# A change to a kernel

A Trainium2 kernel in Tile. Each change is traced through the code before it is run; then its result is given, and at the end why.

## The inputs

From the reference program:

~~~python
D_MODEL = 1024
BATCH = 1
SEQ = 1024
DEPTH = 1
GRID_W = 64
CTX_LEN = 256
RET_HEADS = 8
RET_QK_DIM = 64
RET_V_DIM = 128
RET_QK_WIDTH = RET_HEADS * RET_QK_DIM
RET_V_WIDTH = RET_HEADS * RET_V_DIM
CHUNK = 128
ROPE_BASE = 10000.0
FOURIER_GROUPS = 4
FOURIER_GROUP_DIM = 128
FOURIER_WIDTH = FOURIER_GROUPS * FOURIER_GROUP_DIM
Q_OFF = 0
K_OFF = Q_OFF + RET_QK_WIDTH
V_OFF = K_OFF + RET_QK_WIDTH
G_OFF = V_OFF + RET_V_WIDTH
F_OFF = G_OFF + RET_V_WIDTH
IN_COLS = F_OFF + FOURIER_WIDTH
N_BRANCHES = 2
FFN_DIM = 2816
CONV_W = 3
N_MOD = 6
EPS = 1e-6
kernel_name = "hybrid_retention_fourier_convffn_dit_block"
_drawn_inputs = setup_inputs
def setup_inputs(seed: int = 0) -> dict:
    key = jax.random.key(seed)
    ks = jax.random.split(key, 24)
    def nrm(k, shape, scale):
        return jax.random.normal(k, shape, jnp.float32) * scale
    d = D_MODEL
    base_decay = jnp.log(-jnp.log1p(-(2.0 ** (-5.0 - jnp.arange(RET_HEADS, dtype=jnp.float32)))))
    return {
        "x": nrm(ks[0], (BATCH, SEQ, d), 1.0),
        "c": nrm(ks[1], (BATCH, d), 1.0),
        "ctx": nrm(ks[2], (BATCH, CTX_LEN, d), 1.0),
        "c_ctx": nrm(ks[3], (d,), 1.0),
        "w_mod": nrm(ks[4], (DEPTH, d, N_MOD * d), 0.5 * d ** -0.5),
        "b_mod": nrm(ks[5], (DEPTH, N_MOD * d), 0.01),
        "norm1_w": 1.0 + nrm(ks[6], (DEPTH, d), 0.05),
        "w_in": nrm(ks[7], (DEPTH, d, IN_COLS), d ** -0.5),
        "ret_decay_f": base_decay[None] + nrm(ks[8], (DEPTH, RET_HEADS), 0.1),
        "ret_decay_b": base_decay[None] + nrm(ks[9], (DEPTH, RET_HEADS), 0.1),
        "w_ret_out": nrm(ks[10], (DEPTH, RET_V_WIDTH, d), RET_V_WIDTH ** -0.5),
        "w_four_out": nrm(ks[11], (DEPTH, FOURIER_WIDTH, d), FOURIER_WIDTH ** -0.5),
        "w_branch_gate": nrm(ks[12], (DEPTH, d, N_BRANCHES * d), d ** -0.5),
        "b_branch_gate": nrm(ks[13], (DEPTH, N_BRANCHES * d), 0.01),
        "w_out": nrm(ks[14], (DEPTH, d, d), d ** -0.5),
        "norm2_w": 1.0 + nrm(ks[15], (DEPTH, d), 0.05),
        "w_up": nrm(ks[16], (DEPTH, d, 2 * FFN_DIM), d ** -0.5),
        "conv_w": nrm(ks[17], (DEPTH, CONV_W, 2 * FFN_DIM), CONV_W ** -0.5),
        "conv_b": nrm(ks[18], (DEPTH, 2 * FFN_DIM), 0.01),
        "w_down": nrm(ks[19], (DEPTH, FFN_DIM, d), FFN_DIM ** -0.5),
        "final_norm_w": 1.0 + nrm(ks[20], (d,), 0.05),
    }
def setup_inputs(seed=0):
    import zlib
    import numpy as np
    out = dict(_drawn_inputs(seed))
    spreads = {}
    factors = {'b_mod': 4.894, 'norm1_w': 4.289, 'b_branch_gate': 33.104, 'norm2_w': 3.36, 'conv_b': 8.0}
    for name, (base, spread) in spreads.items():
        noise = np.random.default_rng([zlib.crc32(name.encode()), seed]).standard_normal(out[name].shape)
        drawn = base * np.exp(spread * noise) if base else spread * noise
        out[name] = __import__('jax').numpy.asarray(drawn.astype(out[name].dtype))
    for name, factor in factors.items():
        out[name] = (out[name] * factor).astype(out[name].dtype)
    return out
~~~

## The kernel

This version passes the check below.

~~~python
from contextlib import ExitStack
import concourse.bass as bass
import concourse.tile as tile
from concourse import mybir
from concourse.masks import make_identity
from concourse._compat import with_exitstack
F32 = mybir.dt.float32
F32R = mybir.dt.float32r
I32 = mybir.dt.int32
AF = mybir.ActivationFunctionType
ALU = mybir.AluOpType
PSUM = bass.MemoryType.PSUM
DRAM = bass.MemoryType.DRAM
P = 128
D = 1024
L = 1024
LC = 256
KD = D // P
NT = L // P
H = 8
QK = 64
FF = 2816
NF = FF // P
EPS = 1e-6
GRID_W = 64
T4 = 16
WPRI = 0
ONACT = (1, 1, 0)
MODS = (2, 2, 2, 2)
ONPOOL = (3,5)
SPLIT_U = ((1, 0),)
LOG2E = 1.4426950408889634
MAGIC = 12582912.0
LN2_HI = -0.693359375
LN2_LO = 2.12194440e-4
EXP_C = [1.0, 0.5, 1.0 / 6, 1.0 / 24, 1.0 / 120, 1.0 / 720, 1.0 / 5040]
@with_exitstack
def tile_block(ctx: ExitStack, tc: tile.TileContext, a: dict, out: bass.AP):
    nc = tc.nc
    V, S, T, G = nc.vector, nc.scalar, nc.tensor, nc.gpsimd
    dma = nc.sync.dma_start
    def tt(out, in0, in1, op):
        V.tensor_tensor(out=out, in0=in0, in1=in1, op=op)
    def tsc(out, in0, s1, op0, s2=None, op1=None):
        if op1 is None:
            V.tensor_scalar(out=out, in0=in0, scalar1=s1, scalar2=None, op0=op0)
        else:
            V.tensor_scalar(out=out, in0=in0, scalar1=s1, scalar2=s2, op0=op0, op1=op1)
    def stt(out, in0, s, in1, op0, op1):
        V.scalar_tensor_tensor(out=out, in0=in0, scalar=s, in1=in1, op0=op0, op1=op1)
    ADD, SUB, MUL = ALU.add, ALU.subtract, ALU.mult
    const = ctx.enter_context(tc.tile_pool(name="const", bufs=1))
    wp = ctx.enter_context(tc.tile_pool(name="wp", bufs=2))
    ap = ctx.enter_context(tc.tile_pool(name="ap", bufs=4))
    dr = ctx.enter_context(tc.tile_pool(name="dr", bufs=1, space=DRAM))
    ident = const.tile([P, P], F32, name="ident")
    make_identity(nc, ident)
    silrow = const.tile([P, D], F32, name="silrow")
    modc = const.tile([P, 4, KD], F32, name="modc")
    sel = const.tile([P, 2], F32, name="sel")
    bmodc = const.tile([P, 6, KD], F32, name="bmodc")
    norms = const.tile([P, 2, KD], F32, name="norms")
    a1 = const.tile([P, KD, 2], F32, name="a1")
    b1 = const.tile([P, KD, 2], F32, name="b1")
    a2 = const.tile([P, KD], F32, name="a2")
    b2 = modc[:, 2, :]
    bbg = const.tile([P, 16], F32, name="bbg")
    convw = const.tile([P, 2 * NF, 3], F32, name="convw")
    convb = const.tile([P, 2 * NF], F32, name="convb")
    mhalf = const.tile([P, 4], F32, name="mhalf")
    epsc = const.tile([P, 1], F32, name="epsc")
    ycx = silrow[:, :LC]
    ones = const.tile([P, 256], F32, name="ones")
    V.memset(mhalf, -0.5)
    V.memset(epsc, EPS)
    r_d = dr.tile([H, P, L], F32, name="r_d")
    sr_d = dr.tile([KD, P, L], F32, name="sr_d")
    t_d = dr.tile([KD, P, L], F32, name="t_d")
    g_d = [dr.tile([1, L], F32, name=f"g_d{i}") for i in range(2)]
    def split(hi, lo, src):
        S.copy(hi, src)
        tt(lo, src, hi.bitcast(F32), SUB)
    def wload(w, i, name, scale=None, pool=None):
        hi, lo = ((pool or wp).tile([P, 2048], F32R, tag=f"w{n}", name=f"{name}{i}{n}") for n in ("hi", "lo"))
        for s in range(2):
            raw = wp.tile([P, 1024], F32, tag="wraw", bufs=3, name=f"{name}{i}r{s}")
            dma(raw, w[i, s])
            if scale is not None:
                tt(raw, raw, scale, MUL)
            c = slice(s * 1024, s * 1024 + 1024)
            with tc.high_priority(offset=WPRI):
                split(hi[:, c], lo[:, c], raw)
        return hi, lo
    def wload_k(w, i, name, k=KD, scale=None, pool=None):
        return view(wload(w, i, name, scale, pool), "p (k n) -> p k n", k=k)
    def mm3(o, l, r, first, last):
        T.matmul(o, l[0], r[0], start=first, stop=False)
        T.matmul(o, l[0], r[1], start=False, stop=False)
        T.matmul(o, l[1], r[0], start=False, stop=last)
    def view(w, rest, **kw):
        return tuple(t.rearrange(rest, **kw) for t in w)
    def pick(w, *idx):
        return tuple(t[idx] for t in w)
    ALL = slice(None)
    def blk(i, n=P):
        return slice(i * n, i * n + n)
    pr = [ctx.enter_context(tc.tile_pool(name="pr0", bufs=2, space=PSUM))]
    kps = ctx.enter_context(ExitStack())
    kp = kps.enter_context(tc.tile_pool(name="kp", bufs=1, space=PSUM))
    rcount = [0]
    def mmt(name):
        return pm[0].tile([P, 1024], F32, tag="mm", name=name)
    pm = []
    def rt(name):
        rcount[0] += 1
        return pr[rcount[0] % len(pr)].tile([P, 512], F32, tag="r", name=name)
    def mod_cols(pool, sil, w, j):
        ps = rt(f"m1_{j}p")
        for s in range(2):
            raw = pool.tile([P, 1024], F32, tag="mraw", bufs=8, name=f"m1_{j}r{s}")
            dma(raw, w[j, s])
            for q in range(4):
                T.matmul(ps[32 * q:32 * q + 32, :256], sil[:, 4 * s + q, :], raw[:, blk(q, 256)],
                         start=(s == 0), stop=(s == 1), tile_position=(0, 32 * q))
        rows = pool.tile([P, 256], F32, tag="mrows", bufs=2, name=f"m1_{j}rows")
        S.copy(rows, ps[:, :256])
        pc = ps[:, 256:260]
        for b in range(2):
            T.matmul(pc[:, 2 * b:2 * b + 2], rows[:, blk(b)], sel, start=True, stop=True)
        tsc(a1[:, j, :], pc[:, 0:2], bmodc[:, 0, j:j + 1], ADD, 1.0, ADD)
        tsc(a1[:, j, :], a1[:, j, :], norms[:, 0, j:j + 1], MUL)
        tsc(b1[:, j, :], pc[:, 2:4], bmodc[:, 1, j:j + 1], ADD)
    def mod_dot(i):
        raw = wp.tile([P, 1024], F32, tag="wraw", bufs=3, name=f"mt{i}")
        dma(raw, a["wmT"][i])
        q, j = divmod(i, KD)
        acc = const.tile([P, 2], F32, tag="modh", bufs=2, name=f"mh{i}")
        for h in range(2):
            c = blk(h, 512)
            V.scalar_tensor_tensor(out=raw[:, c], in0=raw[:, c], scalar=1.0, in1=silrow[:, c], op0=MUL, op1=MUL,
                                   accum_out=acc[:, h:h + 1])
        stt(modc[:, q, j:j + 1], acc[:, 0:1], acc[:, 1:2], bmodc[:, 2 + q, j:j + 1], ADD, ADD)
        if j == KD - 1:
            if q == 1:
                stt(a2, modc[:, 1, :], 1.0, norms[:, 1, :], ADD, MUL)
            elif q != 2:
                ps = rt(f"gt{q}")
                T.transpose(out=ps[0:KD, 0:P], in_=modc[:, q, :], identity=ident)
                row = const.tile([KD, P], F32, tag="grow", name=f"gr{q}")
                S.copy(row, ps[0:KD, 0:P])
                dma(g_d[q // 3].rearrange("a (k p) -> (a k) p", p=P), row)
    def t2(pool, name, n=512, dt=F32, tag="t2"):
        return pool.tile([P, 512], dt, tag=tag, bufs=T2[tag], name=name)[:, :n]
    def expo(dst, x, pool, n, shift, lim):
        t1, tr, ti = (t2(pool, f"e{c}", n, dt, "t2b") for c, dt in (("k", F32), ("r", F32), ("i", I32)))
        tsc(x, x, -lim, ALU.max, 88.0, ALU.min)
        tsc(t1, x, LOG2E, MUL, MAGIC, ADD)
        tsc(t1, t1, -MAGIC, ADD)
        stt(tr, t1, LN2_HI, x, MUL, ADD)
        stt(tr, t1, LN2_LO, tr, MUL, ADD)
        tsc(ti, t1, 127.0 + shift, ADD)
        V.tensor_single_scalar(ti, ti, 23, op=ALU.logical_shift_left)
        tsc(t1, tr, EXP_C[6], MUL)
        for c in EXP_C[5::-1]:
            stt(t1, t1, c, tr, ADD, MUL)
        stt(dst, t1, 1.0, ti.bitcast(F32), ADD, MUL)
    def rstd_bc(pool, slices, n, name, y=None):
        ps = rt(f"ss{name}")
        for k in range(KD):
            sq = t2(pool, f"sq{name}{k}", n)
            q = 32 * (k % 4)
            S.activation(sq, slices[k], AF.Square)
            T.matmul(ps[q:q + 32, :n], ones[:, 0:32], sq, start=(k < 4), stop=(k >= 4), tile_position=(0, q))
        part = t2(pool, f"pt{name}", n)
        S.copy(part, ps[:, :n])
        T.matmul(ps[:, :n], ones[:, 128:256], part, start=True, stop=True)
        if y is None:
            y = pool.tile([P, 512], F32, tag="tab", bufs=3, name=f"y{name}")[:, :n]
        u, v = (t2(pool, f"{c}{name}", n) for c in "uv")
        S.activation(y, ps[:, :n], AF.Abs_reciprocal_sqrt, bias=epsc, scale=1.0 / D)
        tsc(v, ps[:, :n], 1.0 / D, MUL, EPS, ADD)
        tt(u, y, y, MUL)
        tt(u, u, v, MUL)
        tsc(u, u, -0.5, MUL, 1.5, ADD)
        tt(y, y, u, MUL)
        return y
    def h_slice(src, y, hi, lo, k, col, on_act):
        m, b = a1[:, k, col:col + 1], b1[:, k, col:col + 1]
        if on_act:
            tt(src, src, y, MUL)
            S.activation(src, src, AF.Identity, bias=b, scale=m)
            split(hi, lo, src)
        else:
            stt(src, src, m, y, MUL, MUL)
            S.activation(hi, src, AF.Identity, bias=b)
            stt(lo, src, b, hi.bitcast(F32), ADD, SUB)
    hT = [tuple(ap.tile([P, KD, 512], F32R, tag="A", name=f"h{t}{n}") for n in "hl") for t in range(2)]
    T2 = {"t2": 5}
    with tc.tile_pool(name="sp", bufs=1) as sp:
        xh = [sp.tile([P, KD, 512], F32, name=f"xh{t}") for t in range(2)]
        ccs = sp.tile([P, KD, 2], F32, name="ccs")
        sil = sp.tile([P, KD, 32], F32, name="sil")
        V.memset(sil, 0.0)
        dma(ccs, a["cc"])
        S.activation(sil[:, :, 0:2], ccs, AF.Silu)
        V.memset(ones[:, 0:128], 1.0)
        V.memset(ones[:, 128:256], 1.0 / 32)
        w0 = [None] * KD
        groups = [(0, slice(0, 256), (0, 1)), (0, slice(256, 512), (2, 3)), (1, slice(0, 512), (4, 5))]
        def load_x(g):
            t, c, _ = groups[g]
            for q in ((0, 1), (2, 3), (4, 5, 6, 7))[g]:
                nk = 4 if g < 2 else 2
                dma(xh[t][:, blk(q % (KD // nk), nk), c], a["xT"][q].rearrange("p (k n) -> p k n", k=nk))
        def x_slices(g):
            t, c, _ = groups[g]
            return [xh[t][:, k, c] for k in range(KD)]
        w0t = [tuple(wp.tile([P, 4, 512], F32R, tag=f"w{n}", name=f"w0{i}{n}") for n in ("hi", "lo")) for i in range(2)]
        def load_w0(q):
            raw = wp.tile([P, 1024], F32, tag="wraw", bufs=3, name=f"w0r{q}")
            dma(raw, a["w_qkv0"][q // 2, q % 2])
            raw = raw.rearrange("p (k n) -> p k n", k=2)
            for k in range(2):
                w0[2 * q + k] = pick(w0t[q // 2], ALL, 2 * (q % 2) + k)
            ks = slice(2 * (q % 2), 2 * (q % 2) + 2)
            split(w0t[q // 2][0][:, ks], w0t[q // 2][1][:, ks], raw)
        def k_step(k, n, ps):
            mm3(ps, pick(hT[n // 4], ALL, k, blk(n % 4)), w0[k], k == 0, k == KD - 1)
        def h_step(g, k):
            t, c, _ = groups[g]
            h_slice(xh[t][:, k, c], ys[g], hT[t][0][:, k, c], hT[t][1][:, k, c], k, 0, ONACT[g])
        def k_steps(g, k):
            for n in groups[g][2]:
                k_step(k, n, psk[n])
        def mod(k):
            if k < KD:
                mod_cols(sp, sil, a["wm1"], k)
                if k % 2 == 0:
                    load_w0(k // 2)
        def rms(g):
            c = groups[g][1]
            return rstd_bc(sp, x_slices(g), c.stop - c.start, f"x{g}")
        psk = [kp.tile([P, 512], F32, name=f"pk{n}") for n in range(6)]
        load_x(0)
        for t, n in ((bmodc, "bmodc"), (norms, "norms"), (sel, "sel")):
            dma(t, a[n])
        ys = [rms(0)]
        mod(0)
        h_step(0, 0)
        k_steps(0, 0)
        load_x(1)
        ys.append(rms(1))
        mod(1)
        h_step(1, 0)
        k_steps(1, 0)
        for g in range(2):
            h_step(g, 1)
            k_steps(g, 1)
        load_x(2)
        mod(2)
        ys.append(rms(2))
        h_step(2, 0)
        for g in range(2):
            h_step(g, 2)
            k_steps(g, 2)
        k_steps(2, 0)
        h_step(2, 1)
        mod(3)
        for k in range(1, KD):
            mod(k + 3)
            if k + 2 < KD:
                h_step(0, k + 2)
                h_step(1, k + 2)
            if k + 1 < KD:
                h_step(2, k + 1)
            if k == 4:
                cs = [sp.tile([P, 4, 256], F32, tag="mraw", bufs=8, name=f"cs{i}") for i in range(2)]
                for i in range(2):
                    dma(cs[i], a["ctxT"][:, 4 * i:4 * i + 4, :])
                rstd_bc(sp, [cs[k // 4][:, k % 4, :] for k in range(KD)], LC, "c", ycx)
            if k > 2:
                k_steps(0, k)
                k_steps(1, k)
            k_steps(2, k)
        psk += [rt(f"pk{n}") for n in (6, 7)]
        for k in range(KD):
            for n in (6, 7):
                k_step(k, n, psk[n])
        wg0 = wload_k(a["w_g"], 0, "wg")
    T2 = {"t2": 4, "t2b": 4}
    with tc.tile_pool(name="rp", bufs=1) as rp:
        def t4(name, shape=(4, 256), dt=F32):
            return rp.tile([P, *shape], dt, tag="t4", bufs=T4, name=name)
        ctt = [t4(f"ctt{i}") for i in range(2)]
        hc = [tuple(t4(f"hc{i}{n}", dt=F32R) for n in "hl") for i in range(2)]
        kcs = t4("kcs", (2, 512))
        s0_all = rp.tile([P, H, P], F32, name="s0_all")
        dec = rp.tile([P, 32], F32, name="dec")
        lg = rp.tile([P, 32], F32, name="lg")
        expc = rp.tile([P, 6], F32, name="expc")
        ropec = rp.tile([P, NT, 2, 32], F32, name="ropec")
        decm = rp.tile([P, 4, P], F32, name="decm")
        sm = rp.tile([P, 56], F32, name="sm")
        smx = rp.tile([P, 56], F32, name="smx")
        for t, n in ((ropec, "ropec"), (dec, "dec"), (expc, "expc"), (decm, "decm")):
            dma(t, a[n])
        for i in range(2):
            dma(ctt[i], a["ctxT"][:, 4 * i:4 * i + 4, :])
        def decay_tables(p):
            x = t2(rp, f"dx{p}", tag="t2b")
            tab = rp.tile([P, 4, P], F32, tag="tab", bufs=1, name=f"tab{p}")
            for i in range(2):
                h = 2 * p + i
                tsc(x[:, blk(i)], decm[:, 0, :], lg[:, h:h + 1], MUL)
                stt(x[:, blk(i)], decm[:, 1, :], lg[:, 8 + h:9 + h], x[:, blk(i)], MUL, ADD)
                tsc(x[:, blk(2 + i)], decm[:, 2 + i, :], lg[:, 24 + 2 * p + i:25 + 2 * p + i], MUL)
            expo(tab.rearrange("p a b -> p (a b)"), x, rp, 512, -3, 84.0)
            for i in range(2):
                stt(tab[:, i, :], ident, 0.125, tab[:, i, :], MUL, ADD)
            return tab
        def in_proj(wk, t, ps):
            for n in range(4):
                for k in range(KD):
                    mm3(ps[:, n, :], pick(hT[t], ALL, k, blk(n)), wk(k), k == 0, k == KD - 1)
        def rope(ps, dst, n0, nt, name):
            pv = ps.rearrange("p n (g two d) -> p n g two d", two=2, d=32)
            qv = dst.rearrange("p n (g two d) -> p n g two d", two=2, d=32)
            c = ropec[:, n0:n0 + nt, 0, :].unsqueeze(2).broadcast_to([P, nt, 4, 32])
            s = ropec[:, n0:n0 + nt, 1, :].unsqueeze(2).broadcast_to([P, nt, 4, 32])
            prod = []
            for i in range(2):
                u, w = [t2(rp, f"ro{name}{i}{j}", P * nt, tag="t2b").rearrange("p (n g d) -> p n g d", n=nt, g=4)
                        for j in range(2)]
                tt(u, pv[:, :, :, 0, :], s if i else c, MUL)
                tt(w, pv[:, :, :, 1, :], c if i else s, MUL)
                prod.append((u, w))
            for i in range(2):
                tt(qv[:, :, :, i, :], *prod[i], ADD if i else SUB)
        def ctx_proj(wk, name):
            ps = rt(name).rearrange("p (n c) -> p n c", n=2)
            for n in range(2):
                for k in range(KD):
                    mm3(ps[:, n, :], pick(hc[k // 4], ALL, k % 4, blk(n)), wk(k), k == 0, k == KD - 1)
            return ps
        def ctx_state(p, wk):
            vc = t2(rp, f"vc{p}").rearrange("p (n c) -> p n c", n=2)
            S.copy(vc, ctx_proj(wk, f"vc{p}"))
            kcfb = t2(rp, f"kcfb{p}").rearrange("p (j h f d) -> p j h f d", j=2, h=2, f=2)
            for j in range(2):
                for f in range(2):
                    c = 16 + 16 * j + 8 * f + 2 * p
                    tt(kcfb[:, j, :, f, :], kcs[:, j, blk(p)].rearrange("p (h d) -> p h d", h=2),
                       sm[:, c:c + 2].unsqueeze(2).broadcast_to([P, 2, QK]), MUL)
            ps = rt(f"s0{p}")
            for i in range(2):
                for j in range(2):
                    T.matmul(ps[:, blk(i)], kcfb[:, j, i].rearrange("p a b -> p (a b)"), vc[:, j, blk(i)],
                             start=(j == 0), stop=(j == 1))
            S.copy(s0_all[:, 2 * p:2 * p + 2, :], ps[:, :256].rearrange("p (h e) -> p h e", h=2))
        def retention(p, qkr, vt, tab, sg):
            kfb = [t4(f"kfb{p}{i}", (NT, P)) for i in range(2)]
            qT = t4(f"qT{p}", (L,))
            kT = t4(f"kT{p}", (L,))
            for i in range(2):
                for t in range(2):
                    for f in range(2):
                        S.mul(kfb[i][:, 4 * t:4 * t + 4, blk(f, QK)], qkr[t][:, :, P + QK * i:P + QK * i + QK],
                              sm[:, 8 * f + 2 * p + i:8 * f + 2 * p + i + 1])
            for i, dst in ((1, kT), (0, qT)):
                for t in range(2):
                    ps = rt(f"tr{p}{t}{i}")
                    for n in range(4):
                        T.transpose(out=ps[:, blk(n)], in_=qkr[t][:, n, blk(i)], identity=ident)
                    S.copy(dst[:, blk(t, 512)], ps)
            qfb, ss = [], []
            for i in range(2):
                h = 2 * p + i
                hp = blk(i, QK)
                qfb.append(t4(f"qfb{h}", (L,)))
                ss.append(t4(f"ss{h}", (NT, P)))
                s = ss[i]
                S.copy(s[0:64, 0, :], s0_all[0:64, h, :])
                S.copy(s[64:128, NT - 1, :], s0_all[64:128, h, :])
                kv = [rt(f"kv{h}{t}") for t in range(2)]
                for n in range(NT):
                    T.matmul(kv[n // 4][:, blk(n % 4)], kfb[i][:, n, :], vt[n // 4][:, n % 4, blk(i)],
                             start=True, stop=True)
                for n in range(NT - 1):
                    stt(s[0:64, n + 1, :], s[0:64, n, :], sm[0:64, 48 + h:49 + h],
                        kv[n // 4][0:64, blk(n % 4)], MUL, ADD)
                    m = NT - 1 - n
                    stt(s[64:128, m - 1, :], s[64:128, m, :], sm[64:128, 48 + h:49 + h],
                        kv[m // 4][64:128, blk(m % 4)], MUL, ADD)
                for f in range(2):
                    tt(qfb[i][blk(f, QK), :].rearrange("p (n c) -> p n c", n=NT),
                       qT[hp, :].rearrange("p (n c) -> p n c", n=NT),
                       tab[hp, 2 + f, :].unsqueeze(1).broadcast_to([QK, NT, P]), MUL)
            for i in range(2):
                for t in range(2):
                    h = 2 * p + i
                    hp = blk(i, QK)
                    sc = rt(f"sc{h}{t}")
                    for n in range(4):
                        c = blk(4 * t + n)
                        T.matmul(sc[:, blk(n)], kT[hp, c], qT[hp, c], start=True, stop=True)
                    pt = t2(rp, f"pt{h}{t}").rearrange("p (n c) -> p n c", n=4)
                    tt(pt, sc.rearrange("p (n c) -> p n c", n=4),
                       tab[:, i, :].unsqueeze(1).broadcast_to([P, 4, P]), MUL)
                    o = rt(f"o{h}{t}")
                    for n in range(4):
                        T.matmul(o[:, blk(n)], pt[:, n, :], vt[t][:, n, blk(i)], start=True, stop=False)
                        T.matmul(o[:, blk(n)], qfb[i][:, blk(4 * t + n)], ss[i][:, 4 * t + n, :],
                                 start=False, stop=True)
                    st = rp.tile([P, 4, 6], F32, tag="st", bufs=2, name=f"st{h}{t}")
                    mv = rp.tile([P, 4, 2], F32, tag="mv", bufs=2, name=f"mv{h}{t}")
                    rs = rp.tile([P, 4], F32, tag="rst", bufs=2, name=f"rst{h}{t}")
                    nm = rp.tile([P, 4], F32, tag="nm", bufs=2, name=f"nm{h}{t}")
                    for n in range(4):
                        V.bn_stats(st[:, n, :], o[:, blk(n)])
                        V.bn_aggr(mv[:, n, :], st[:, n, :])
                    tsc(rs, mv[:, :, 1], EPS, ADD)
                    G.tensor_tensor(out=rs, in0=rs, in1=mhalf, op=ALU.pow)
                    stt(nm, mv[:, :, 0], -1.0, rs, MUL, MUL)
                    on = t2(rp, f"on{h}{t}").rearrange("p (n c) -> p n c", n=4)
                    for n in range(4):
                        S.activation(on[:, n, :], o[:, blk(n)], AF.Identity, bias=nm[:, n:n + 1],
                                     scale=rs[:, n:n + 1])
                    ot = rt(f"ot{h}{t}")
                    for n in range(4):
                        T.transpose(out=ot[:, blk(n)], in_=on[:, n, :], identity=ident)
                    ro = t2(rp, f"rr{h}{t}")
                    tt(ro, ot, sg[i][:, blk(t, 512)], MUL)
                    dma(r_d[h][:, blk(t, 512)], ro)
        def gate_proj(p, w):
            sg = []
            for i in range(2):
                ps = mmt(f"g{p}{i}")
                for t in range(2):
                    for k in range(KD):
                        mm3(ps[:, blk(t, 512)], pick(w, ALL, k, blk(i)), pick(hT[t], ALL, k), k == 0, k == KD - 1)
                sg.append(t4(f"sg{p}{i}", (L,)))
                S.activation(sg[i], ps, AF.Silu)
            return sg
        def qkv_tiles(p):
            return [t4(f"qkr{p}{t}") for t in range(2)], [t4(f"v{p}{t}") for t in range(2)]
        qkr, vt = qkv_tiles(0)
        for n in range(NT):
            ps = psk[n].rearrange("p (n c) -> p n c", n=1)
            t, c = n // 4, slice(n % 4, n % 4 + 1)
            S.copy(qkr[t][:, c, :], ps[:, :, 0:256])
            S.copy(vt[t][:, c, :], ps[:, :, 256:512])
            if n % 4 == 3:
                rope(qkr[t], qkr[t], 4 * t, 4, f"0{t}")
        kps.close()
        pm.append(ctx.enter_context(tc.tile_pool(name="pm", bufs=2, space=PSUM)))
        pr.append(ctx.enter_context(tc.tile_pool(name="pr1", bufs=2, space=PSUM)))
        cs = [ctt[k // 4][:, k % 4, :] for k in range(KD)]
        for k in range(KD):
            h_slice(cs[k], ycx, hc[k // 4][0][:, k % 4, :], hc[k // 4][1][:, k % 4, :], k, 1, True)
        expo(lg, dec, rp, 32, 0, 87.0)
        tsc(lg, lg, -1.0, MUL)
        for f in range(2):
            tsc(smx[:, blk(f, 8)], lg[:, blk(f, 8)], expc[:, f:f + 1], MUL)
            for i in range(2):
                tsc(smx[:, 16 + 16 * i + 8 * f:24 + 16 * i + 8 * f], lg[:, blk(f, 8)],
                    expc[:, 2 + 2 * i + f:3 + 2 * i + f], MUL)
        tsc(smx[:, 48:56], lg[:, 16:24], float(P), MUL)
        expo(sm, smx, rp, 56, 0, 87.0)
        tab = decay_tables(0)
        sg = gate_proj(0, wg0)
        for i in range(2):
            w = wload_k(a["w_kc"], i, "wkc")
            S.copy(kcs[:, :, blk(i, 256)], ctx_proj(lambda k: pick(w, ALL, k), f"kc{i}"))
        for p in range(4):
            w = wload_k(a["w_v"], p, "wvc")
            ctx_state(p, lambda k: pick(w, ALL, k))
        dma(silrow, a["crow"].partition_broadcast(P))
        S.activation(silrow, silrow, AF.Silu)
        mods = list(range(4 * KD))
        def run_mods(n):
            for _ in range(min(n, len(mods))):
                mod_dot(mods.pop(0))
        retention(0, qkr, vt, tab, sg)
        for p in range(1, 4):
            qkr, vt = qkv_tiles(p)
            w = wload_k(a["w_qk"], p - 1, "wqk")
            for t in range(2):
                ps = mmt(f"qk{p}{t}").rearrange("p (n c) -> p n c", n=4)
                in_proj(lambda k: pick(w, ALL, k), t, ps)
                S.copy(qkr[t], ps)
                rope(qkr[t], qkr[t], 4 * t, 4, f"{p}{t}")
            w = wload_k(a["w_v"], p, "wv")
            for t in range(2):
                ps = mmt(f"v{p}{t}").rearrange("p (n c) -> p n c", n=4)
                in_proj(lambda k: pick(w, ALL, k), t, ps)
                S.copy(vt[t], ps)
            tab = decay_tables(p)
            run_mods(MODS[0])
            sg = gate_proj(p, wload_k(a["w_g"], p, "wg"))
            run_mods(MODS[1])
            retention(p, qkr, vt, tab, sg)
        for t, n in ((bbg, "bbg"), (convw, "convw"), (convb, "convb")):
            dma(t, a[n])
        def gate(w, js, cs, ss, name):
            pss = [mmt(f"{name}{c}") for c in cs]
            for t in range(2):
                for j, ps in zip(js, pss):
                    for k in range(KD):
                        mm3(ps[:, blk(t, 512)], pick(w, ALL, k, blk(j)), pick(hT[t], ALL, k), k == 0, k == KD - 1)
            for c, ps, s in zip(cs, pss, ss):
                S.activation(s, ps, AF.Sigmoid, bias=bbg[:, c:c + 1])
        for i in range(4):
            w = wload_k(a["w_bg"], i, "wbr")
            for j in range(2):
                s = t4(f"sr{2 * i + j}", (L,))
                gate(w, (j,), (2 * i + j,), (s,), "gr")
                dma(sr_d[2 * i + j], s)
                run_mods(MODS[2])
    with tc.tile_pool(name="zp", bufs=1) as zp, tc.tile_pool(name="fp", bufs=1) as fp:
        z = tuple(zp.tile([P, 4, L], F32R, name=f"z{n}") for n in "hl")
        fourc = zp.tile([P, 2304], F32, name="fourc")
        cdft = zp.tile([P, 256], F32, name="cdft")
        dma(fourc, a["fourc"])
        dma(cdft, a["cdft"])
        def fourier(g, ps):
            f = fp.tile([P, L], F32, tag="f", name=f"f{g}")
            S.copy(f, ps)
            eo = fp.tile([P, L], F32, tag="eo", name=f"eo{g}")
            e, o = eo[:, :512], eo[:, 512:]
            tt(e, f[:, :512], f[:, 512:], ADD)
            tt(o, f[:, :512], f[:, 512:], SUB)
            F = fp.tile([P, L], F32, tag="F", name=f"F{g}")
            for op, c in ((SUB, 1), (ADD, 256)):
                tt(F[:, c:c + 255], o[:, 1:256], o[:, 511:256:-1], op)
            S.copy(F[:, 0:1], o[:, 0:1])
            S.copy(F[:, 511:512], o[:, 256:257])
            tt(F[:, 768:1024], e[:, 0:256], e[:, 256:512], ADD)
            d = f[:, 0:256]
            tt(d, e[:, 0:256], e[:, 256:512], SUB)
            for op, c in ((SUB, 513), (ADD, 640)):
                tt(F[:, c:c + 127], d[:, 1:128], d[:, 255:128:-1], op)
            S.copy(F[:, 512:513], d[:, 0:1])
            S.copy(F[:, 767:768], d[:, 128:129])
            X = fp.tile([P, 10, P], F32, tag="X", name=f"X{g}")
            C, SN = cdft[:, 0:128], cdft[:, 128:256]
            for lo, blocks in ((0, [(0, C), (1, C), (2, SN), (3, SN)]), (4, [(4, C), (5, SN)]),
                               (6, [(6, cdft), (7, cdft)])):
                pc = rt(f"X{g}{lo}")
                c = 0
                for b, m in blocks:
                    n = m.shape[1]
                    T.matmul(pc[:, c:c + n], F[:, blk(b)], m, start=True, stop=True)
                    c += n
                V.tensor_copy(X[:, lo:lo + c // P, :], pc[:, :c].rearrange("p (b n) -> p b n", n=P))
            po, pe = rt(f"zo{g}"), rt(f"ze{g}")
            for i in range(2):
                T.matmul(po[:, 0:256], X[:, i, :], fourc[:, blk(i, 256)], start=(i == 0), stop=(i == 1))
            for i in range(2):
                T.matmul(po[:, 256:512], X[:, 2 + i, :], fourc[:, blk(2 + i, 256)], start=(i == 0), stop=(i == 1))
            T.matmul(pe[:, 0:128], X[:, 4, :], fourc[:, 1024:1152], start=True, stop=True)
            T.matmul(pe[:, 128:256], X[:, 5, :], fourc[:, 1152:1280], start=True, stop=True)
            for i in range(4):
                T.matmul(pe[:, 256:512], X[:, 6 + i, :], fourc[:, 1280 + 256 * i:1536 + 256 * i],
                         start=(i == 0), stop=(i == 3))
            q = fp.tile([P, 384], F32, tag="q", bufs=1, name=f"q{g}")
            S.copy(q[:, 0:256], po[:, 256:512])
            S.copy(q[:, 256:384], pe[:, 128:256])
            zf = fp.tile([P, L], F32, tag="zf", bufs=1, name=f"zf{g}")
            tt(zf[:, 1:512:2], po[:, 0:256], q[:, 0:256], SUB)
            tt(zf[:, 1023:512:-2], po[:, 0:256], q[:, 0:256], ADD)
            tt(zf[:, 2:511:4], pe[:, 0:128], q[:, 256:384], SUB)
            tt(zf[:, 1022:513:-4], pe[:, 0:128], q[:, 256:384], ADD)
            S.copy(zf[:, 0:1024:4], pe[:, 256:512])
            split(z[0][:, g, :], z[1][:, g, :], zf)
        for i in range(2):
            w = wload_k(a["w_f"], i, "wf")
            for j in range(2):
                ps = mmt(f"f{i}{j}")
                for t in range(2):
                    for k in range(KD):
                        mm3(ps[:, blk(t, 512)], pick(w, ALL, k, blk(j)), pick(hT[t], ALL, k), k == 0, k == KD - 1)
                fourier(2 * i + j, ps)
        wfo = None
        for i in range(4):
            w = wload_k(a["w_bg"], 4 + i, "wbf")
            if i % 2 == 0:
                wfo = wload_k(a["w_four"], i // 2, "wfo", 4, pool=zp)
            ss = [fp.tile([P, L], F32, tag="s", bufs=2, name=f"s{2 * i + j}") for j in range(2)]
            if i == 3:
                gate(w, (0, 1), (14, 15), ss, "gf")
            for j in range(2):
                m = 2 * i + j
                if i < 3:
                    gate(w, (j,), (8 + m,), (ss[j],), "gf")
                ps = mmt(f"fo{m}")
                for t in range(2):
                    for k in range(4):
                        mm3(ps[:, blk(t, 512)], pick(wfo, ALL, k, blk(m % 4)), pick(z, ALL, k, blk(t, 512)),
                            k == 0, k == 3)
                tt(ss[j], ss[j], ps, MUL)
                dma(t_d[m], ss[j])
                run_mods(MODS[3])
    def load_r(t):
        r = tuple(ap.tile([P, KD, 512], F32R, tag="A", name=f"r{t}{n}") for n in "hl")
        for q in range(4):
            raw = wp.tile([P, 1024], F32, tag="wraw", bufs=3, name=f"rraw{t}{q}")
            raw = raw.rearrange("p (h n) -> p h n", h=2)
            hs = slice(2 * q, 2 * q + 2)
            dma(raw, r_d[hs, :, blk(t, 512)].rearrange("h p n -> p h n"))
            split(r[0][:, hs, :], r[1][:, hs, :], raw)
        return r
    cp = ctx.enter_context(tc.tile_pool(name="cp", bufs=1))
    acc = [cp.tile([P, 4, L], F32, name=f"acc{t}") for t in range(2)]
    h2 = []
    def sum_sq(junk, src, ss, i):
        S.activation(junk, src, AF.Square, accum_out=ss[:, i:i + 1])
    def rms_rstd(ss):
        tt(ss[:, 0:1], ss[:, 0:1], ss[:, 1:2], ADD)
        tsc(ss[:, 0:1], ss[:, 0:1], 1.0 / D, MUL, EPS, ADD)
        G.tensor_tensor(out=ss[:, 0:1], in0=ss[:, 0:1], in1=mhalf[:, 0:1], op=ALU.pow)
        return ss[:, 0:1]
    def ssq(name):
        return const.tile([P, 2], F32, tag="ssq", bufs=8, name=f"ssq{name}")
    with tc.tile_pool(name="mp", bufs=2) as mp, tc.tile_pool(name="bp", bufs=2) as bp:
        g1 = mp.tile([P, L], F32, tag="g1", bufs=1, name="g1")
        dma(g1, g_d[0].partition_broadcast(P))
        r = load_r(0)
        for t in range(2):
            y = tuple((ap if t == 0 else bp).tile([P, KD, 512], F32R, tag="A" if t == 0 else "B", name=f"y{t}{n}")
                      for n in "hl")
            for i in range(4):
                w = wload_k(a["w_ret"], i, f"wr{t}")
                sr = mp.tile([P, 2, 512], F32, tag="xn", bufs=4, name=f"sr{t}{i}")
                tf = mp.tile([P, 2, 512], F32, tag="xn", bufs=4, name=f"tf{t}{i}")
                ms = slice(2 * i, 2 * i + 2)
                dma(sr, sr_d[ms, :, blk(t, 512)].rearrange("m p n -> p m n"))
                dma(tf, t_d[ms, :, blk(t, 512)].rearrange("m p n -> p m n"))
                ps = mmt(f"re{t}{i}").rearrange("p (m n) -> p m n", m=2)
                for j in range(2):
                    for k in range(KD):
                        mm3(ps[:, j, :], pick(w, ALL, k, blk(j)), pick(r, ALL, k), k == 0, k == KD - 1)
                for j in (slice(0, 2),) if i < 3 else (slice(0, 1), slice(1, 2)):
                    tt(sr[:, j], sr[:, j], ps[:, j], MUL)
                    tt(sr[:, j], sr[:, j], tf[:, j], ADD)
                    ys = slice(2 * i + j.start, 2 * i + j.stop)
                    split(y[0][:, ys, :], y[1][:, ys, :], sr[:, j])
            for n in range(4):
                dma(acc[t][:, n, :], a["xn"][4 * t + n])
            for i in range(4):
                w = wload_k(a["w_out"], i, f"wo{t}")
                if t == 0 and i == 2:
                    r = load_r(1)
                ps = mmt(f"wo{t}{i}").rearrange("p (n c) -> p n c", n=4) if i < 3 else None
                gb = g1[:, blk(i, 256)].unsqueeze(1)
                for n in range(4):
                    pn = ps[:, n, :] if i < 3 else rt(f"wo{t}{i}{n}")[:, :256]
                    for k in range(KD):
                        mm3(pn, pick(y, ALL, k, blk(n)), pick(w, ALL, k), k == 0, k == KD - 1)
                    if i == 3:
                        d = acc[t][:, n, blk(i, 256)]
                        tmp = mp.tile([P, L], F32, tag="xn", bufs=4, name=f"xt{t}{i}{n}")[:, :256]
                        tt(tmp, pn, g1[:, blk(i, 256)], MUL)
                        tt(d, d, tmp, ADD)
                        sum_sq(pn, d, sqs[n], 1)
                if i < 3:
                    tmp = mp.tile([P, 4, 256], F32, tag="xn", bufs=4, name=f"xt{t}{i}")
                    d = acc[t][:, :, blk(i, 256)]
                    tt(tmp, ps, gb.broadcast_to([P, 4, 256]), MUL)
                    tt(d, d, tmp, ADD)
                if i == 2:
                    sqs = [ssq(f"b{t}{n}") for n in range(4)]
                    junk = mp.tile([P, L], F32, tag="xn", bufs=4, name=f"junk{t}")
                    for n in range(4):
                        sum_sq(junk[:, 0:768], acc[t][:, n, 0:768], sqs[n], 0)
            h2.append(tuple(ap.tile([P, KD, 512], F32R, tag="A", name=f"h2{t}{n}") for n in "hl"))
            dg = mp.tile([P, 4, P], F32, tag="dg", bufs=1, name=f"dg{t}")
            for n in range(4):
                tsc(dg[:, n, :], ident, rms_rstd(sqs[n]), MUL)
            ps = rt(f"rb{t}")
            T.matmul(ps, ones[:, 0:128], dg.rearrange("p n c -> p (n c)"), start=True, stop=True)
            rb = mp.tile([P, 512], F32, tag="rb", bufs=1, name=f"rb{t}")
            S.copy(rb, ps)
            for k in range(KD):
                ps = rt(f"tr{t}{k}")
                for n in range(4):
                    T.transpose(out=ps[:, blk(n)], in_=acc[t][:, n, blk(k)], identity=ident)
                hf = mp.tile([P, 512], F32, tag="rraw", bufs=2, name=f"h2f{t}{k}")
                hi, lo = h2[t][0][:, k, :], h2[t][1][:, k, :]
                stt(hf, ps, a2[:, k:k + 1], rb, MUL, MUL)
                S.activation(hi, hf, AF.Identity, bias=b2[:, k:k + 1])
                stt(lo, hf, b2[:, k:k + 1], hi.bitcast(F32), ADD, SUB)
    with tc.tile_pool(name="ff", bufs=2) as ff:
        g2 = ff.tile([P, L], F32, tag="g2", bufs=1, name="g2")
        fnw = ff.tile([P, L], F32, tag="fnw", bufs=1, name="fnw")
        dma(g2, g_d[1].partition_broadcast(P))
        dma(fnw, a["fnw"].partition_broadcast(P))
        pts = []
        def down(q):
            last = q == NF // 2 - 1
            w = wload_k(a["w_down"], q, "wd", 2, scale=g2)
            for n in range(NT):
                src = acc[n // 4][:, n % 4, :]
                ss = ssq(f"f{n}") if last else None
                for c in range(2):
                    ps = rt(f"d{q}{n}{c}")
                    for k in range(2):
                        mm3(ps, pick(pts[q], ALL, k, blk(n)), pick(w, ALL, k, blk(c, 512)), k == 0, k == 1)
                    d = src[:, blk(c, 512)]
                    tt(d, d, ps, ADD)
                    if last:
                        sum_sq(ps, d, ss, c)
                if last:
                    rs = rms_rstd(ss)
                    ot = ff.tile([P, L], F32, tag="t", bufs=5, name=f"out{n}")
                    for c in ((0, 1024),) if n < NT - 2 else ((0, 512), (512, 1024)):
                        c = slice(*c)
                        if n in ONPOOL:
                            S.mul(ot[:, c], src[:, c], rs)
                            G.tensor_tensor(out=ot[:, c], in0=ot[:, c], in1=fnw[:, c], op=MUL)
                        else:
                            stt(ot[:, c], src[:, c], rs, fnw[:, c], MUL, MUL)
                        dma(out[blk(n), c], ot[:, c])
        for i in range(NF):
            w = wload_k(a["w_up"], i, "wu")
            u = []
            for j in range(2):
                c = i + NF * j
                if (i, j) in SPLIT_U:
                    halves = [rt(f"u{i}{j}{t}") for t in range(2)]
                    pss = [(halves[t], 512 * t, 512) for t in range(2)]
                else:
                    ps = mmt(f"u{i}{j}")
                    halves = [ps[:, blk(t, 512)] for t in range(2)]
                    pss = [(ps, 0, L)]
                for t in range(2):
                    for k in range(KD):
                        mm3(halves[t], pick(w, ALL, k, blk(j)), pick(h2[t], ALL, k), k == 0, k == KD - 1)
                tl = ff.tile([P, L], F32, tag="t", bufs=5, name=f"t{i}{j}")
                for ps, o, n in pss:
                    S.activation(tl[:, o:o + n], ps, AF.Identity, bias=convb[:, c:c + 1], scale=convw[:, c, 1:2])
                for ps, o, n in pss:
                    e = min(o + n, L - 1)
                    stt(tl[:, o + 1:e + 1], ps[:, 0:e - o], convw[:, c, 0:1], tl[:, o + 1:e + 1], MUL, ADD)
                    b = max(o - 1, 0)
                    stt(tl[:, b:o + n - 1], ps[:, b + 1 - o:n], convw[:, c, 2:3], tl[:, b:o + n - 1], MUL, ADD)
                u.append(tl)
            S.activation(u[0], u[0], AF.Gelu_apprx_tanh)
            tt(u[0], u[0], u[1], MUL)
            if i % 2 == 0:
                pt = tuple(ff.tile([P, 2, L], F32R, tag=f"p{n}", name=f"p{i}{n}") for n in "hl")
            split(pt[0][:, i % 2, :], pt[1][:, i % 2, :], u[0])
            if i % 2 == 1:
                pts.append(pt)
                if i > 1:
                    down(i // 2 - 1)
        down(NF // 2 - 1)
def _layouts(x, c, ctx, c_ctx, w_mod, b_mod, norm1_w, w_in, ret_decay_f, ret_decay_b, w_ret_out, w_four_out,
             w_branch_gate, b_branch_gate, w_out, norm2_w, w_up, conv_w, conv_b, w_down, final_norm_w):
    import numpy as np
    f32 = np.float32
    C = np.ascontiguousarray
    def cols(w, idx):
        kt = w.shape[0] // P
        s = w[:, idx].reshape(kt, P, len(idx)).transpose(1, 0, 2).reshape(P, 2, -1)
        return s.transpose(1, 0, 2)
    def chunks(w, groups):
        return C(np.stack([cols(w, g) for g in groups]))
    def rng(a, n):
        return np.arange(a, a + n)
    o = {}
    xs, cx = x[0], ctx[0]
    xT = xs.T.reshape(KD, P, 2, 512).transpose(2, 1, 0, 3)
    x0 = xT[0].reshape(P, 2, 4, 2, 256).transpose(3, 1, 0, 2, 4).reshape(4, P, 1024)
    x1 = xT[1].reshape(P, 4, 1024).transpose(1, 0, 2)
    o["xT"] = C(np.concatenate([x0, x1]))
    o["xn"] = C(xs.reshape(NT, P, D))
    o["ctxT"] = C(cx.T.reshape(KD, P, LC).transpose(1, 0, 2))
    o["cc"] = C(np.stack([c[0], c_ctx], -1).reshape(KD, P, 2).transpose(1, 0, 2))
    wm, bm = w_mod[0], b_mod[0]
    pair = lambda i0, i1: [np.concatenate([rng(i0 * D + P * j, P), rng(i1 * D + P * j, P)]) for j in range(KD)]
    o["wm1"] = chunks(wm, pair(1, 0))
    o["wmT"] = C(wm.reshape(D, 6, KD, P)[:, [2, 4, 3, 5]].transpose(1, 2, 3, 0).reshape(4 * KD, P, D))
    o["crow"] = C(c[0:1])
    bs = bm.reshape(6, KD, P)
    o["bmodc"] = C(bs[[1, 0, 2, 4, 3, 5]].transpose(2, 0, 1))
    o["norms"] = C(np.stack([norm1_w[0], norm2_w[0]]).reshape(2, KD, P).transpose(2, 0, 1))
    o["fnw"] = C(final_norm_w[None])
    wi = w_in[0]
    ko, vo, go, fo = 512, 1024, 2048, 3072
    qk = [np.concatenate([rng(P * p, P), rng(ko + P * p, P)]) for p in range(4)]
    qkv0 = np.concatenate([qk[0], rng(vo, 256)])
    o["w_qkv0"] = C(np.stack([cols(wi[512 * i:512 * i + 512], qkv0) for i in range(2)]))
    o["w_qk"] = chunks(wi, qk[1:])
    o["w_v"] = chunks(wi, [rng(vo + 256 * p, 256) for p in range(4)])
    o["w_g"] = chunks(wi, [rng(go + 256 * p, 256) for p in range(4)])
    o["w_f"] = chunks(wi, [rng(fo + 256 * i, 256) for i in range(2)])
    o["w_kc"] = chunks(wi, [rng(ko + 256 * i, 256) for i in range(2)])
    o["w_bg"] = chunks(w_branch_gate[0], [rng(256 * i, 256) for i in range(8)])
    o["bbg"] = C(b_branch_gate[0].reshape(16, P).T)
    o["w_ret"] = chunks(w_ret_out[0], [rng(256 * i, 256) for i in range(4)])
    o["w_four"] = chunks(w_four_out[0], [rng(512 * i, 512) for i in range(2)])
    o["w_out"] = chunks(w_out[0], [rng(256 * i, 256) for i in range(4)])
    o["w_up"] = chunks(w_up[0], [np.concatenate([rng(P * i, P), rng(FF + P * i, P)]) for i in range(NF)])
    o["w_down"] = C(w_down[0].reshape(NF // 2, 2, P, D))
    o["convw"] = C(conv_w[0].T.reshape(2 * NF, P, 3).transpose(1, 0, 2))
    o["convb"] = C(conv_b[0].reshape(2 * NF, P).T)
    df, db = ret_decay_f[0], ret_decay_b[0]
    dec = np.empty((P, 32), f32)
    dec[:, 0:8], dec[:, 8:16] = df, db
    dec[:64, 16:24], dec[64:, 16:24] = df, db
    for h in range(H):
        r = slice(64 * (h % 2), 64 * (h % 2) + 64)
        dec[r, 24 + 2 * (h // 2)], dec[r, 25 + 2 * (h // 2)] = df[h], db[h]
    o["dec"] = dec
    s = np.arange(P)
    l = np.arange(LC).reshape(2, P)
    o["expc"] = C(np.stack([127 - s, s, 255 - l[0], l[0], 255 - l[1], l[1]], -1).astype(f32))
    d = s[None, :] - s[:, None]
    one = np.ones((P, 1))
    o["decm"] = C(np.stack([np.maximum(d, 0), np.maximum(-d, 0), one * (s + 1), one * (128 - s)], 1).astype(f32))
    t = np.arange(L)
    inv = (f32(10000.0) ** (-np.arange(16, dtype=f32) / f32(16))).astype(f32)
    ang = np.concatenate([(t // GRID_W).astype(f32)[:, None] * inv, (t % GRID_W).astype(f32)[:, None] * inv], 1)
    cs = np.stack([np.cos(ang), np.sin(ang)], 1).astype(f32)
    o["ropec"] = C(cs.reshape(NT, P, 2, 32).transpose(1, 0, 2, 3))
    def dft(ll, kk, n, fn):
        return fn(2 * np.pi * ((ll[:, None] * kk[None, :]) % n) / n)
    sc = 1.0 / np.sqrt(1024.0 * 128.0)
    j, m = 2 * np.arange(256) + 1, 2 * np.arange(128) + 1
    l0, q = np.arange(256), np.arange(256)
    sp = lambda w: [w[:128], w[128:]]
    four = sp(dft(l0, j, 1024, np.cos)) + sp(dft(l0 + 1, j, 1024, np.sin)) \
        + [dft(s, m, 512, np.cos), dft(s + 1, m, 512, np.sin)] \
        + [w for u, v in zip(sp(dft(l0, q, 256, np.cos)), sp(-dft(l0, q, 256, np.sin))) for w in (u, v)]
    o["fourc"] = C((np.concatenate(four, 1) * sc).astype(f32))
    o["cdft"] = C(np.concatenate([dft(s, s, 128, np.cos), dft(s, s, 128, np.sin)], 1).astype(f32))
    sel = np.zeros((P, 2), f32)
    sel[0::32, 0] = 1
    sel[1::32, 1] = 1
    o["sel"] = sel
    return o
def kernel(**inputs):
    import numpy as np
    import concourse.bacc as bacc
    from concourse.bass_utils import run_bass_kernel_spmd
    arrays = _layouts(**{k: np.asarray(v) for k, v in inputs.items()})
    nc = bacc.Bacc("TRN2", target_bir_lowering=False, num_devices=1)
    aps = {n: nc.dram_tensor(n, v.shape, mybir.dt.from_np(v.dtype), kind="ExternalInput").ap()
           for n, v in arrays.items()}
    out = nc.dram_tensor("out", (L, D), F32, kind="ExternalOutput").ap()
    with tile.TileContext(nc, schedule_with_timeline_sim=True) as tc:
        tile_block(tc, aps, out)
    r = run_bass_kernel_spmd(nc, [arrays], core_ids=[0])
    return r.results[0]["out"].reshape(1, L, D)
~~~

## The check

Each version is built for the chip and then run in the instruction-level simulator with its race detector on. The run must end, and the outputs must be finite and agree with the reference within bounds. A version can fail by a data race, a semaphore race, a deadlock, NaN or inf, wrong values, a read of memory that it has not written, or a refusal by the build. The simulator fills memory that was never written with NaN and refuses most reads of bytes that still belong to an earlier tile. Tile gives a tile its slot at its first write; tiles of one tag take their slots in the order in which the code first writes them, while other ready work may be reordered; a deadlock over slots is found when the kernel is built.

## Change 1, to the kernel above

~~~diff
--- before.py
+++ after.py
@@ -26,7 +26,7 @@
 T4 = 16
 WPRI = 0
 ONACT = (1, 1, 0)
-MODS = (2, 2, 2, 2)
+MODS = (2, 1, 2, 2)
 ONPOOL = (3,5)
 SPLIT_U = ((1, 0),)
 LOG2E = 1.4426950408889634
@@ -287,7 +287,7 @@
             for n in (6, 7):
                 k_step(k, n, psk[n])
         wg0 = wload_k(a["w_g"], 0, "wg")
-    T2 = {"t2": 4, "t2b": 4}
+    T2 = {"t2": 5, "t2b": 3}
     with tc.tile_pool(name="rp", bufs=1) as rp:
         def t4(name, shape=(4, 256), dt=F32):
             return rp.tile([P, *shape], dt, tag="t4", bufs=T4, name=name)
~~~

### Trace

1. Hunks, in order.
   - `MODS = (2, 1, 2, 2)`: the second `run_mods` in the `p` loop pops one `mod_dot` per trip instead of two. This touches `mods`, tag `wraw`, tag `modh`, tag `grow`, `modc`, `a2`, `g_d`, the place of `rt("gt0")` in the PSUM rotation, and the place of `rt("gt3")` in the code.
   - `T2 = {"t2": 5, "t2b": 3}`: in pool `rp`, tag `t2` gains a slot and tag `t2b` loses one. The shape is still `[P, 512]` in 4-byte types.

2. Are all 32 `mod_dot` items still run? The `p` loop gives 3·2 + 3·1 = 9. The gate loop makes 8 calls of 2, so 25. The Fourier loop also makes 8 calls of 2, and the 7 left go as 2, 2, 2, 1. `min(n, len(mods))` makes the remaining calls empty. All 32 run, items 0 to 31.

3. Do the readers come after the writers? Item 7 writes `g_d[0]`; it now falls in the `p=3` call of `MODS[0]` (items 6, 7). `g1` is loaded after the Fourier block. Item 15 forms `a2` and item 23 finishes `b2`, both in the gate loop, and `h2` reads them much later. Item 31 is popped at m=3 of the Fourier loop, and `g2` is loaded in `ff`. `silrow`, `modc` and the `wraw` ring belong to `const` and `wp`, both still open. Every read follows its write.

4. Can the moved `rt` tiles trap a PSUM slot? `gt0` now comes between `decay_tables(3)` and `gate_proj(3)`, where no earlier `rt` tile has a pending later use. `gt3` comes after `tt(ss[j], ss[j], ps, MUL)`, where `ps` is an `mmt` tile. Each is read by `S.copy(row, ...)`. The parity of `rcount` shifts, but each of the two pools has two slots, and `retention` holds at most `kv` x2, or `sc`, `o`, `ot` in turn. No trap.

5. Space: `t2` plus `t2b` was 8 tiles of 2048 bytes, and 5+3 is again 8. No growth.

6. `expo` under 3 slots. `decay_tables` has `x` in `t2b`, then `t1`, `tr`, `ti`: four tiles. First writes are x, t1, tr, ti. The last read of `x` is `stt(tr, t1, LN2_HI, x, MUL, ADD)`, two instructions before `tsc(ti, t1, 127.0 + shift, ADD)`. Thus `ti` takes the slot of `x`. Calls on `lg` and `sm` use only three tiles. This closes, for p=0 and p=3 alike.

7. `rope` under 3 slots. First writes are u0, w0, u1, w1, and only then comes `tt(qv[:, :, :, i, :], *prod[i], ...)`. Written order would hold four tiles at once. w1 needs the slot of u0 or w0, and these are freed by the i=0 combination, which stands later in the code. Is that a cycle?
   - The i=0 combination reads u0 and w0, both written, and writes `qv[...,0,:]`.
   - `dst` is the same tile as `ps` (`rope(qkr[t], qkr[t], ...)`). Its write must follow the reads of half 0, `pv[:, :, :, 0, :]`, made by u0 and u1. Both precede w1.
   - w1 reads `pv[:, :, :, 1, :]`, offset 32 in each 64-element group. The combination writes offsets 0 to 31. No element is common.
   
   By data, the i=0 combination is ready while w1 waits, and it is other ready work that may be placed earlier. It releases u0, then w1 gets a slot, then the i=1 combination follows. The order of first writes within `t2b` is kept.

8. The remaining doubt: if the dependency record treated the interleaved halves as one span, the combination would wait for w1 and w1 for u0, a deadlock at build. The printed lines do not show how such spans are compared, and the Trainium skill does not say. The element sets themselves are disjoint.

9. Is hoisting safe for values? w1 reads only half 1, and the i=1 combination, which writes half 1, needs w1 as an operand. The hoisted write cannot spoil w1. Across calls (t=0, t=1), the next u0 takes a slot released by a finished combination.

10. Tag `t2` with 5: users `vc`, `kcfb`, `pt`, `on`, `rr` each need at most two together. A larger ring adds no wait.

11. Weighing: `MODS` is harmless. The riskiest access is the first write of w1 in `rope`. It is closed by the disjoint index in `qv[:, :, :, i, :]` and the freedom to place the i=0 combination first. A build-time deadlock there is the only serious alternative. The forecast is a pass with real doubt.

Verdict before the run: it passes the check (chance of passing: 56 in 100).

### Result

The version passed the check.

## Why change 1 passed

A near version deadlocked:

~~~text
DeadlockException: Deadlock detected!
Tile ro0010_795 (needed by I-797, InstTensorTensor from kernel.py::43) is waiting for a slot of tag 't2b' of pool 'rp' (bufs=2); all of that tag's slots are held by ro0000_791, ro0001_792.
Tile vc3_1379 (needed by I-1380, InstMatmult from kernel.py::97) is waiting for a slot of tag 'r' of pool 'pr1' (bufs=2); all of that tag's slots are held by vc1_1235, vc2_1307.
Tile v10_1954 (needed by I-1955, InstMatmult from kernel.py::97) is waiting for a slot of tag 'mm' of pool 'pm' (bufs=2); all of that tag's slots are held by qk10_1728, qk11_1836.
[cut]
~~~

From that version to this one:

~~~diff
--- before.py
+++ after.py
@@ -24,8 +24,8 @@
 EPS = 1e-6
 GRID_W = 64
-T4 = 18
+T4 = 16
 WPRI = 0
 ONACT = (1, 1, 0)
-MODS = (2, 2, 2, 2)
+MODS = (2, 1, 2, 2)
 ONPOOL = (3,5)
 SPLIT_U = ((1, 0),)
@@ -288,5 +288,5 @@
                 k_step(k, n, psk[n])
         wg0 = wload_k(a["w_g"], 0, "wg")
-    T2 = {"t2": 2, "t2b": 2}
+    T2 = {"t2": 5, "t2b": 3}
     with tc.tile_pool(name="rp", bufs=1) as rp:
         def t4(name, shape=(4, 256), dt=F32):
~~~

The place where it could most easily have broken is `rope`. It writes four `t2b` tiles before its first combination, `tt(qv[:, :, :, i, :], *prod[i], ADD if i else SUB)`, and the ring now has three slots.

The call is in place, `rope(qkr[t], qkr[t], ...)`. So the i=0 combination, which writes half 0, must follow the reads of half 0 by the first product of each pair, `ro0000` and `ro0010`. With three slots those two and `ro0001` fit. The combination does not touch half 1, so it can run before the fourth product and release two slots.

The near version's message shows the limit. With `"t2b": 2`, `ro0010` waits for a slot while `ro0000` and `ro0001` hold both. Their release needs the i=0 combination, which must wait for `ro0010` to read half 0. That is a cycle. The third slot in `T2 = {"t2": 5, "t2b": 3}` removes it. The `vc3` and `v10` lines are likely blocked behind it. The slot waits come from the message, the write-after-read order from the code.

`expo` also fits: `x` has its last read before `ti` is first written. The `MODS` edit still runs all 32 items.

On a chip. No chip run of this version is shown, and a pass in the simulator leaves that open.

The trace in hindsight. The forecast was right. Step 7 decided it: three slots admit the second reader of half 0, and the disjoint halves let the i=0 combination go before the fourth product. Step 8 left open whether interleaved halves are compared as one span. The pass settles this for `rope`: had the combination been tied to the fourth product's read of half 1, three slots would have deadlocked. The trace did not state that two slots would fail. That step rested on builder behaviour not printed.

To carry over. When a tag's `bufs` is cut, find the earliest instruction that releases a slot and count the tiles that must be written before it or by it, including readers that an in-place write has to follow: the tag needs at least that many slots.
